# A change to a kernel

A Trainium2 kernel in raw Bass. Each change is traced through the code before it is run; then its result is given, and at the end why.

## The inputs

From the reference program:

~~~python
D_MODEL = 1024
BATCH = 1
SEQ = 1024
DEPTH = 2
DEC_BATCH = 8
DEC_SEQ = 4
PAST_LEN = 2048
PAGE_SIZE = 128
D_MIX = D_MODEL
H_A = 4
W_A = (3 * D_MIX) // 8
DV_A = W_A // H_A
DK_A = DV_A // 2
CHUNK_A = 128
POOL_WINDOWS = (2, 4, 8, 16)
G_B = 4
W_B = D_MIX // 4
CG_B = W_B // G_B
POOL_HIST = 15
DH_C = 64
W_C = D_MIX - W_A - W_B
H_C = W_C // DH_C
Q_BLOCK = 128
D_FF = 4 * D_MODEL
EPS = 1e-6
FGATE_BIAS_C = 3.0
IN_SIZES = (H_A * DK_A, H_A * DK_A, W_A, H_A, H_A, W_A, W_B, W_C, W_C, W_C, H_C)
N_IN = H_A * DK_A * 2 + W_A * 2 + H_A * 2 + W_B + W_C * 3 + H_C
kernel_name = "hymba_mlstm_pool_fox_decode_step"
_drawn_inputs = setup_inputs
def setup_inputs(seed: int = 0) -> dict:
    key = jax.random.key(seed)
    ks = jax.random.split(key, 26)
    f32 = jnp.float32
    def nrm(k, shape, s):
        return jax.random.normal(k, shape, f32) * s
    n_pages = PAST_LEN // PAGE_SIZE
    n_phys = (5 * DEC_BATCH * n_pages + 3) // 4
    page_table = jax.random.permutation(ks[0], n_phys)[:DEC_BATCH * n_pages].reshape(DEC_BATCH, n_pages).astype(jnp.int32)
    off_fa = col_offset(4)
    off_fc = col_offset(10)
    gate_off = jnp.zeros((N_IN,), f32)
    gate_off = gate_off.at[off_fa:off_fa + H_A].set(jnp.linspace(3.0, 6.0, H_A))
    gate_off = gate_off.at[off_fc:off_fc + H_C].set(FGATE_BIAS_C)
    return {
        "x_prompt": nrm(ks[1], (BATCH, SEQ, D_MODEL), 1.0),
        "x_sample": nrm(ks[2], (DEC_BATCH, DEC_SEQ, D_MODEL), 1.0),
        "c_prompt": nrm(ks[3], (BATCH, D_MODEL), 1.0),
        "c_sample": nrm(ks[4], (DEC_BATCH, D_MODEL), 1.0),
        "cache_k": nrm(ks[5], (DEPTH, n_phys, PAGE_SIZE, H_C, DH_C), 1.0),
        "cache_v": nrm(ks[6], (DEPTH, n_phys, PAGE_SIZE, H_C, DH_C), 1.0),
        "cache_logf": jax.nn.log_sigmoid(nrm(ks[7], (DEPTH, n_phys, PAGE_SIZE, H_C), 1.0) + FGATE_BIAS_C),
        "page_table": page_table,
        "state_C": nrm(ks[8], (DEPTH, DEC_BATCH, H_A, DV_A, DK_A), 0.1),
        "state_n": nrm(ks[9], (DEPTH, DEC_BATCH, H_A, DK_A), 0.1),
        "state_m": nrm(ks[10], (DEPTH, DEC_BATCH, H_A), 0.5),
        "state_pool": nrm(ks[11], (DEPTH, DEC_BATCH, POOL_HIST, W_B), 1.0),
        "w_ada": nrm(ks[12], (DEPTH, D_MODEL, 6 * D_MODEL), 0.5 * D_MODEL ** -0.5),
        "b_ada": nrm(ks[13], (DEPTH, 6 * D_MODEL), 0.02),
        "g_norm1": 1.0 + nrm(ks[14], (DEPTH, D_MODEL), 0.05),
        "g_norm2": 1.0 + nrm(ks[15], (DEPTH, D_MODEL), 0.05),
        "w_in": nrm(ks[16], (DEPTH, D_MODEL, N_IN), D_MODEL ** -0.5),
        "b_in": nrm(ks[17], (DEPTH, N_IN), 0.02) + gate_off[None, :],
        "g_head_a": 1.0 + nrm(ks[18], (DEPTH, H_A, DV_A), 0.05),
        "w_pool": nrm(ks[19], (DEPTH, G_B, CG_B, CG_B), CG_B ** -0.5),
        "s_pool": 1.0 + nrm(ks[20], (DEPTH, W_B), 0.1),
        "w_out": nrm(ks[21], (DEPTH, D_MIX, D_MODEL), D_MIX ** -0.5),
        "w_up": nrm(ks[22], (DEPTH, D_MODEL, D_FF), D_MODEL ** -0.5),
        "w_down": nrm(ks[23], (DEPTH, D_FF, D_MODEL), D_FF ** -0.5),
        "g_final": 1.0 + nrm(ks[24], (D_MODEL,), 0.05),
    }
def setup_inputs(seed=0):
    import zlib
    import numpy as np
    out = dict(_drawn_inputs(seed))
    spreads = {}
    factors = {'cache_logf': 4.945, 'g_head_a': 8.0, 's_pool': 3.16}
    for name, (base, spread) in spreads.items():
        noise = np.random.default_rng([zlib.crc32(name.encode()), seed]).standard_normal(out[name].shape)
        drawn = base * np.exp(spread * noise) if base else spread * noise
        out[name] = __import__('jax').numpy.asarray(drawn.astype(out[name].dtype))
    for name, factor in factors.items():
        out[name] = (out[name] * factor).astype(out[name].dtype)
    return out
~~~

## The kernel

This version passes the check below. Parts that the changes do not touch are left out, as marked.

~~~python
import numpy as np
import concourse.bass as bass
from concourse import mybir
from concourse.alu_op_type import AluOpType as ALU
F32, F32R, I32 = mybir.dt.float32, mybir.dt.float32r, mybir.dt.int32
ACT = mybir.ActivationFunctionType
AXX = mybir.AxisListType.X
P = 128
LAYERS, DM, DFF = 2, 1024, 4096
SEQ, NB, NT = 1024, 8, 4
NS = NB * NT
TOK = SEQ + NS
NCH, CW = 3, TOK // 3
KT = DM // P
CH = SEQ // P
TT = CH + 1
HA, DK, DV = 4, 48, 96
HC, DH = 6, 64
HIST = 15
PAGES, PG = 16, 128
PAST = PAGES * PG
# ... lines 22 to 24 left out
QA, KA, OA, VA, U, QC, KC, VC, GT, NF = 0, 2, 4, 7, 10, 12, 15, 18, 21, 22
# ... lines 26 to 32 left out
CONST, NCONST = columns([("ident", P), ("tri", P), ("ones", P), ("head", HC * P), ("pair", 2 * P), ("rep", 32),
                         ("block", NS), ("later", NT), ("batch", NB), ("count", 2 * 16), ("width", 2),
                         ("scale", NF), ("eps", 1)])
PARAM, NPARAM = columns([("b_in", NF), ("b_ada", 48), ("g1", KT), ("g2", KT), ("head", 3), ("pool", 2),
                         ("wpool", 2 * P), ("m0", NB)])
def trunk(nc, xT, cT, consts, params, g_final, w_ada, w_in, w_out, w_ff, state, hist, kT, v, lfT, pages,
# ... lines 39 to 46 left out
    def tile(name, shape, offset, dt=F32):
        made[name] = made.get(name, 0) + 1
        assert made[name] == 1
        return nc.alloc_sbuf_tensor_at(name, shape, dt, offset=offset)
    ROW = TOK * 4
    con = tile("con", [P, NCONST], region(NCONST * 4))
    par = tile("par", [P, NPARAM], region(NPARAM * 4))
    mod = tile("mod", [P, 48, 9], region(48 * 9 * 4))
    cs = tile("cs", [P, KT, 9], region(KT * 9 * 4))
    gfin = tile("gfin", [P, KT], region(KT * 4))
    ptab = tile("ptab", [1, NB * PAGES], region(NB * PAGES * 4), I32)
    aH0, aL0 = region(KT * ROW), region(KT * ROW)
    F0 = region(NF * ROW)
    T0 = region(4 * ROW + 512)
    W0 = region(24576)
    assert T0 == F0 + NF * ROW
    aH = tile("aH", [P, KT, TOK], aH0, F32R)
# ... lines 64 to 69 left out
    raw = [tile(f"raw{s}", [P, KT, P], W0 + 4096 * s) for s in range(2)]
    whi = [tile(f"whi{s}", [P, KT, P], W0 + 4096 * (2 + s), F32R) for s in range(2)]
    wlo = [tile(f"wlo{s}", [P, KT, P], W0 + 4096 * (4 + s), F32R) for s in range(2)]
    wada = [tile(f"wada{s}", [P, KT, 256], W0 + 8192 * s) for s in range(3)]
    work = [tile(f"work{s}", [P, TOK], W0 + ROW * s) for s in range(5)]
    ev = [tile(f"ev{s}", [P, TOK], T0 + ROW * r) for s, r in enumerate((2, 3, 0))]
# ... lines 76 to 82 stand in the diff
    def c(name, rows=P):
        return con[0:rows, CONST[name]]
    def pr(name):
        return par[:, PARAM[name]]
    ident = con[:, CONST["ident"]]
# ... lines 88 to 94 left out
    def chain_on(eng, done, base=0):
        n = [0]
        def link(ins):
            n[0] += 1
            ins.then_inc(done, 1)
            eng.wait_ge(done, base + n[0])
        return link
    i_in, i_sig, i_cs = sem("start_loaded"), sem("start_sigmoid"), sem("start_silu")
    with nc.Block() as block:
        @block.sync
        def _(sp):
            sp.dma_start(cs[:], cT).then_inc(i_in, 16)
            sp.dma_start(con[:], consts).then_inc(i_in, 16)
            sp.dma_start(gfin[:], g_final).then_inc(i_in, 16)
            sp.dma_start(ptab[:], pages).then_inc(i_in, 16)
            sp.dma_start(x[:], xT).then_inc(i_in, 16)
            sp.wait_ge(i_in, 80)
        @block.scalar
        def _(act):
            act.wait_ge(i_in, 80)
            nc.scalar.activation(work[0][:, 0:KT * 9], cs[:].rearrange("p a b -> p (a b)"), ACT.Sigmoid).then_inc(i_sig, 1)
        @block.vector
        def _(dve):
# ... lines 118 to 136 stand in the diff
                        load(i, s)
            @block.tensor
# ... lines 139 to 148 stand in the diff
                with pe.Fori(1, N // 3) as i:
# ... lines 150 to 193 stand in the diff
                    sp.dma_start(x_spill, x[:]).then_inc(spilled, 16)
                    sp.wait_ge(spilled, 16)
            @block.tensor
            def _(pe):
                pe_rms(pe)
            @block.scalar
            def _(act):
                act_rms(act)
                for k in range(KT):
                    t = work[k % 4]
# ... lines 204 to 218 stand in the diff
                    nc.vector.tensor_tensor(aL[:, k, :], work[k % 4][:], aH[:, k, :].bitcast(F32), ALU.subtract).then_inc(low, 1)
                for k in range(KT):
                    t = work[k % 4]
                    if k >= 4:
                        dve.wait_ge(low, k - 3)
                    link(nc.vector.tensor_tensor(t[:], x[:, k, :], rs[:], ALU.mult))
                    s = t[:, SEQ:TOK].rearrange("p (b t) -> p b t", b=NB)
                    link(nc.vector.tensor_tensor(s, s, per_token(mod[:, sc + k, 1:9]), ALU.mult))
                    nc.vector.tensor_tensor(s, s, per_token(mod[:, sh + k, 1:9]), ALU.add).then_inc(scaled, 1)
# ... lines 228 to 230 left out
    def stream(name, l, weights, n_panels):
        s = {"loaded": [sem(f"{name}_loaded{i}") for i in range(2)]}
        for n in ("high", "split", "done", "room", "chain", "chain_in"):
            s[n] = sem(f"{name}_{n}")
# ... lines 235 to 248 left out
                nc.gpsimd.tensor_copy(whi[p][:], raw[p][:]).then_inc(s["high"], 1)
# ... lines 250 to 274 left out
    def projection(l):
        s, sync_part, pool_part = stream("in", l, w_in, NF)
        biased = sem("in_biased")
        with nc.Block() as block:
# ... lines 279 to 281 left out
            def _(pe):
                with pe.Fori(0, NF // 2) as i:
                    for p in range(2):
                        pe.wait_ge(s["split"], 2 * i + p + 1)
                        pe.wait_ge(s["room"], 2 * i + p + 1)
                        panel_product(p, aH, aL).then_inc(s["done"], 1)
            @block.vector
            def _(dve):
                nc.vector.tensor_tensor(pr("b_in"), pr("b_in"), c("scale"), ALU.mult).then_inc(biased, 1)
            @block.scalar
            def _(act):
                act.sem_inc(s["room"], 2)
                act.wait_ge(biased, 1)
                with act.Fori(0, NF // 2) as i:
                    for p in range(2):
                        j = 2 * i + p
                        act.wait_ge(s["done"], j + 1)
                        nc.scalar.activation(F[:, bass.ds(j, 1), :].rearrange("p a (c n) -> p (a c) n", c=NCH), banks(p),
                                             ACT.Identity, scale=con[:, bass.ds(CONST["scale"].start + j, 1)],
                                             bias=par[:, bass.ds(PARAM["b_in"].start + j, 1)]).then_inc(s["room"], 1)
    vA = tile("vA", [P, TT, HA, DV + 1], aH0)
    vC = tile("vC", [P, TT, HC * DH], aH0 + 13984)
# ... lines 304 to 319 left out
    def rows_and_values(l):
        st, sc_, turned, moved, zeroed = (sem(f"rows_{n}") for n in ("store", "chain", "turned", "moved", "zeroed"))
# ... lines 322 to 326 left out
        with nc.Block() as block:
# ... lines 328 to 339 left out
            def _(pool):
                nc.gpsimd.memset(R3[:], 0.0).then_inc(zeroed, 1)
                nc.gpsimd.memset(cols[:], 1.0).then_inc(zeroed, 1)
                nc.gpsimd.memset(vA[:], 1.0).then_inc(zeroed, 1)
                nc.gpsimd.memset(qB[:], 0.0).then_inc(zeroed, 1)
                nc.gpsimd.memset(num[:], 0.0).then_inc(zeroed, 1)
                nc.gpsimd.memset(CT[:], 0.0).then_inc(zeroed, 1)
                for z in qz:
                    nc.gpsimd.memset(z[:], 0.0).then_inc(zeroed, 1)
# ... lines 349 to 374 left out
            def _(act):
                link = chain_on(act, abs_done)
                A = work[2]
# ... lines 378 to 394 left out
                for t in range(TT):
                    n = min(P, TOK - t * P)
                    src = PS[0:n, t // 4, (t % 4) * P:(t % 4 + 1) * P].rearrange("p (r q) -> p r q", r=4)[:, 0:3, 0:HA]
# ... lines 398 to 454 left out
        S = {n: sem(f"mlstm_{n}") for n in names}
        st = sem("mlstm_store")
# ... lines 457 to 540 left out
            def _(pool):
                for u, (ch, n) in enumerate(units):
                    pool.wait_ge(S["exp"], u + 1)
                    v_ = E[u % 2][0:n, :].rearrange("p (h t) -> p h t", h=HA)[:, :, 0:n]
                    nc.gpsimd.affine_select(out=v_, in_=v_, compare_op=ALU.is_ge, fill=0.0, base=0,
                                            pattern=[[0, HA], [1, n]], channel_multiplier=-1).then_inc(S["masked"], 1)
# ... lines 547 to 594 left out
            def _(sp):
                sp.wait_ge(S["state"], CH)
                for e in range(2):
                    sp.dma_start(o_C[bass.ds(l, 1), 64 * e:64 * e + 64].rearrange("a p b n -> (a p) b n"),
                                 CT[64 * e:64 * e + 64].rearrange("p (b e) n -> p b e n", e=2)[:, :, e]).then_inc(st, 16)
                sp.wait_ge(S["state"], CH + 1)
                sp.dma_start(o_Cs[bass.ds(l, 1)].rearrange("a p b n -> (a p) b n"), C0[:]).then_inc(st, 16)
                sp.wait_ge(st, 48)
    def mlstm_out(l):
        chain, squared, rooted, ready, turned, joined = (sem(f"heads_{n}") for n in ("chain", "sum", "root", "ready", "turned", "joined"))
# ... lines 605 to 632 left out
            def _(act):
                act.wait_ge(squared, 1)
                nc.scalar.activation(s2, s0, ACT.Sqrt, scale=1.0 / DV, bias=c("eps")).then_inc(rooted, 1)
# ... lines 636 to 651 left out
    def pooling(l):
        ld, chain, ready, prod, moved, st = (sem(f"pool_{n}") for n in ("loaded", "chain", "ready", "product", "moved", "store"))
        with nc.Block() as block:
            @block.sync
            def _(sp):
                with nc.allow_non_contiguous_dma(reason="rows of 15"):
                    for j in range(2):
                        sp.dma_start(ext[:, j, :, 0:HIST], hist[bass.ds(l, 1), :, j].rearrange("a p b n -> (a p) b n")).then_inc(ld, 16)
                sp.wait_ge(ready, 1)
                sp.dma_start(o_pool[bass.ds(l, 1)].rearrange("a p b n -> (a p) b n"), tail[:]).then_inc(st, 16)
                for j in range(2):
                    sp.dma_start(o_pools[bass.ds(l, 1), :, j].rearrange("a p b n -> (a p) b n"), ext[:, j, :, NT:NT + HIST]).then_inc(st, 16)
                sp.wait_ge(st, 48)
            @block.vector
            def _(dve):
# ... lines 667 to 676 left out
                for j in range(2):
# ... lines 678 to 700 left out
                    dve.sem_inc(prod, 1)
            @block.tensor
            def _(pe):
                for j in range(2):
                    pe.wait_ge(prod, j + 1)
                    for n in range(NCH):
                        last = nc.tensor.matmul(PS[:, 3 * j + n, 0:CW], par[:, PARAM["wpool"]][:, j * P:(j + 1) * P],
                                                ubar[:, j, n * CW:(n + 1) * CW], start=True, stop=True)
                    last.then_inc(moved, 1)
            @block.scalar
            def _(act):
# ... lines 712 to 717 stand in the diff
    fo = F0
    Otok = tile("Otok", [P, HC * DH], fo)
    stats = tile("stats", [P, 3, 2], fo + 1536)
    Frow = tile("Frow", [P, SEQ], fo + 2048)
    onesr = tile("onesr", [P, SEQ], fo + 2048 + 4096)
    def fox_prompt(l):
        S = {n: sem(f"fox_{n}") for n in ("chain", "frow", "fb", "qk", "t", "exp", "turn", "pt", "pv", "o", "oturn", "omoved")}
        units = [(qb, h) for qb in range(CH) for h in range(HC)]
# ... lines 726 to 731 stand in the diff
                for h in range(HC):
                    for n in range(2):
                        i = 2 * h + n
                        if i >= 4:
                            pe.wait_ge(S["fb"], i - 3)
                        nc.tensor.matmul(PS[:, i % 4, :], con[0:HC, CONST["head"]][:, h * P:(h + 1) * P], Frow[0:HC, n * 512:(n + 1) * 512],
                                         start=True, stop=True).then_inc(S["turn"], 1)
                pe.wait_ge(S["fb"], 2 * HC)
# ... lines 740 to 784 left out
            def _(dve):
# ... lines 786 to 789 left out
                for i in range(NU + 2):
                    if i < NU:
# ... lines 792 to 797 left out
                        nc.vector.tensor_tensor_reduce(out=Trow[i % 2][:, 0:n], in0=Fb[:, h, 0:n], in1=PS[:, b:b + 2, :].rearrange("p a n -> p (a n)")[:, 0:n],
                                                       scale=1.0, scalar=3.0e38, op0=ALU.add, op1=ALU.min,
                                                       accum_out=stats[:, 0, i % 2:i % 2 + 1]).then_inc(S["t"], 1)
# ... lines 801 to 810 left out
            def _(act):
                for i in range(2 * HC):
                    act.wait_ge(S["turn"], i + 1)
                    nc.scalar.activation(Fb[:, i // 2, (i % 2) * 512:(i % 2 + 1) * 512], PS[:, i % 4, :], ACT.Copy).then_inc(S["fb"], 1)
                for i in range(NU + 4):
                    if i < NU:
# ... lines 817 to 821 left out
                        nc.scalar.activation(Trow[i % 2][:, 0:n], Trow[i % 2][:, 0:n], ACT.Exp, scale=-1.0,
                                             bias=stats[:, 0, i % 2:i % 2 + 1], accum_out=inv[i % 4][:]).then_inc(S["exp"], 1)
                    if 0 <= i - 1 < NU:
                        u = i - 1
                        n = units[u][0] + 1
                        act.wait_ge(S["turn"], 2 * HC + u + 1)
                        if u >= 2:
                            act.wait_ge(S["pv"], u - 1)
                        for a in range((n + 3) // 4):
                            m = min(4, n - 4 * a)
                            last = nc.scalar.activation(PT[u % 2][:, 4 * a:4 * a + m, :],
                                                        PS[:, 4 + a, 0:m * P].rearrange("p (k n) -> p k n", k=m), ACT.Copy)
                        last.then_inc(S["pt"], 1)
                    if 0 <= i - 4 < NU and units[i - 4][1] == HC - 1:
                        qb = units[i - 4][0]
                        act.wait_ge(S["oturn"], qb + 1)
# ... lines 838 to 913 stand in the diff
                    last.then_inc(S["newf"], 1)
                    for b in range(4):
                        for j in range(3):
                            t0 = SEQ + (4 * g + b) * NT
                            last = nc.tensor.matmul(PS[32 * b:32 * b + 32, 7, 0:NT], Qb[:, 4 * g + b, j, :], F[:, KC + j, t0:t0 + NT],
                                                    start=j == 0, stop=j == 2, skip_group_check=True)
                    last.then_inc(S["snew"], 1)
                    for qd in range(QUADS):
# ... lines 922 to 933 stand in the diff
                        if g or a >= 2:
# ... lines 935 to 963 stand in the diff
                        h = 2 * j + e
                        last = nc.vector.tensor_copy(Qb[r, :, j, h * NT:(h + 1) * NT], F[r, QC + j, SEQ:TOK].rearrange("p (b t) -> p b t", b=NB))
# ... lines 966 to 1001 stand in the diff
                            r = slice(64 * e, 64 * e + 64)
                            src = PS[r, 5, j * P:(j + 1) * P].rearrange("p (b n) -> p b n", b=4)[:, :, h * NT:(h + 1) * NT]
                            last = nc.vector.tensor_copy(mix[r, 5 + j, SEQ + 16 * g:SEQ + 16 * g + 16].rearrange("p (b t) -> p b t", b=4), src)
# ... lines 1005 to 1019 stand in the diff
        with nc.Block() as block:
            @block.sync
            def _(sp):
                sp.dma_start(x[:], x_spill).then_inc(reload, 16)
                sync_part(sp)
            block.gpsimd(pool_part)
            @block.tensor
            def _(pe):
                pe.wait_ge(split, KT)
                with pe.Fori(0, KT // 2) as i:
                    for p in range(2):
                        pe.wait_ge(s["split"], 2 * i + p + 1)
                        pe.wait_ge(s["room"], 2 * i + p + 1)
                        panel_product(p, aH, aL).then_inc(s["done"], 1)
            @block.scalar
            def _(act):
                for k in range(KT):
                    nc.scalar.activation(aH[:, k, :], mix[:, k, :], ACT.Copy).then_inc(high, 1)
                act.sem_inc(s["room"], 2)
                evacuate(act, s, used, [(KT // 2, 0, ACT.Copy)], None)
            @block.vector
            def _(dve):
                for k in range(KT):
                    dve.wait_ge(high, k + 1)
# ... lines 1044 to 1052 left out
        for pairs, first, func in runs:
# ... lines 1054 to 1059 left out
    def mlp(l):
        s, sync_part, pool_part = stream("ff", l, w_ff, 2 * KT * FF_GROUPS)
        used, hidden, c2 = (sem(f"ff_{n}") for n in ("used", "hidden", "hidden_chain"))
        with nc.Block() as block:
# ... lines 1064 to 1079 left out
            def _(act):
                act.sem_inc(s["room"], 2)
                with act.Fori(0, FF_GROUPS) as g:
                    evacuate(act, s, used, [(KT // 2, 0, ACT.Relu), (KT // 2, KT, ACT.Copy)], g)
            @block.vector
            def _(dve):
                dve.sem_inc(used, 2)
                with dve.Fori(0, FF_GROUPS) as g:
                    with dve.Fori(0, KT // 2) as i:
                        for p in range(2):
# ... lines 1090 to 1099 left out
                            dve.sem_inc(used, 1)
                    with dve.Fori(0, KT // 2) as i:
                        for p in range(2):
                            j = 2 * i + p
                            dve.wait_ge(s["room"], 16 * g + KT + j + 3)
                            link = chain_on(dve, s["chain"], (KT * g + j) * 2)
                            add_residual(link, ev[p], G2, j, used)
    def final(l):
# ... lines 1108 to 1114 stand in the diff
            @block.scalar
            def _(act):
                act_rms(act)
# ... lines 1118 to 1124 stand in the diff
                        dve.wait_ge(stored, 16 * (k - 3))
                    nc.vector.scalar_tensor_tensor(work[k % 4][:], x[:, k, :], gfin[:, k:k + 1], rs[:], ALU.mult, ALU.mult).then_inc(ready, 1)
            @block.sync
            def _(sp):
                for k in range(KT):
# ... lines 1130 to 1136 stand in the diff
             "rows": rows_and_values, "mlstm": mlstm, "mlstm_out": mlstm_out, "pooling": pooling, "fox_prompt": fox_prompt,
             "fox_sample": fox_sample, "out": out_projection, "norm2": lambda l: normalise(l, "norm2", SC2, SH2, False),
             "mlp": mlp}[stage](l)
        with nc.Block() as block:
            @block.sync
# ... lines 1142 to 1147 stand in the diff
FINAL = True
RUN_LAYERS = LAYERS
def tiles_of(a, n_out):
    L, i, o = a.shape
# ... lines 1152 to 1194 left out
def kernel(**a):
# ... lines 1196 to 1198 left out
    L = LAYERS
# ... lines 1200 to 1206 left out
    params = np.zeros((L, P, NPARAM), np.float32)
# ... lines 1208 to 1256 left out
    lf = r["o_lf"].transpose(0, 2, 1)
# ... lines 1258 to 1264 left out
~~~

## The check

Each version is built for the chip and then run in the instruction-level simulator with its race detector on. The run must end, and the outputs must be finite and agree with the reference within bounds. A version can fail by a data race, a semaphore race, a deadlock, NaN or inf, wrong values, a read of memory that it has not written, or a refusal by the build. The simulator fills memory that was never written with NaN and refuses most reads of bytes that still belong to an earlier tile.

## Change 1, to the kernel above

~~~diff
--- before.py
+++ after.py
@@ -76,7 +76,10 @@
     res = tile("res", [P, NB, NT], T0 + 4 * ROW)
     PS = nc.alloc_psum_tensor("PS", [P, 8, 512], F32)
     sems = []
+    cleared = []
     def sem(name):
+        if cleared:
+            return cleared.pop()
         s = nc.alloc_semaphore(name)
         sems.append(s)
         return s
@@ -118,19 +121,21 @@
             dve.wait_ge(i_sig, 1)
             flat = cs[:].rearrange("p a b -> p (a b)")
             nc.vector.tensor_tensor(flat, flat, work[0][:, 0:KT * 9], ALU.mult).then_inc(i_cs, 1)
+    first = len(sems)
+    modrow = tile("modrow", [9, 6 * DM], F0 + KT * ROW)
     def modulation(l):
         loaded = [sem(f"ada_loaded{s}") for s in range(3)]
-        done, moved, lp = sem("ada_done"), sem("ada_moved"), sem("ada_params")
+        done, moved, lp, turned, chain = sem("ada_done"), sem("ada_moved"), sem("ada_params"), sem("ada_turned"), sem("ada_chain")
         N = 24
         with nc.Block() as block:
             @block.sync
             def _(sp):
-                sp.dma_start(par[:], params[bass.ds(l, 1)].rearrange("a p n -> (a p) n")).then_inc(lp, 16)
                 def load(i, s):
                     sp.dma_start(wada[s][:], w_ada[bass.ds(l * N + 3 * i + s, 1)].rearrange("a p k n -> (a p) k n"))\
                         .then_inc(loaded[s], 16)
                 for s in range(3):
                     load(0, s)
+                sp.dma_start(par[:], params[bass.ds(l, 1)].rearrange("a p n -> (a p) n")).then_inc(lp, 16)
                 with sp.Fori(1, N // 3) as i:
                     for s in range(3):
                         sp.wait_ge(done, 3 * i + s - 2)
@@ -139,10 +144,8 @@
             def _(pe):
                 def panel(i, s):
                     pe.wait_ge(loaded[s], 16 * i + 16)
-                    for n in range(2):
-                        for k in range(KT):
-                            last = nc.tensor.matmul(PS[:, 2 * s + n, 0:9], wada[s][:, k, n * P:(n + 1) * P], cs[:, k, :],
-                                                    start=k == 0, stop=k == KT - 1)
+                    for k in range(KT):
+                        last = nc.tensor.matmul(PS[0:9, s, 0:256], cs[:, k, :], wada[s][:, k, :], start=k == 0, stop=k == KT - 1)
                     last.then_inc(done, 1)
                 for s in range(3):
                     panel(0, s)
@@ -150,44 +153,58 @@
                     for s in range(3):
                         pe.wait_ge(moved, 3 * i + s - 2)
                         panel(i, s)
+                pe.wait_ge(moved, N)
+                for t in range(48):
+                    last = nc.tensor.transpose(PS[:, 3, 9 * t:9 * t + 9], modrow[:, t * P:(t + 1) * P], ident[0:9, 0:9])
+                last.then_inc(turned, 1)
+            @block.scalar
+            def _(act):
+                with act.Fori(0, N // 3) as i:
+                    for s in range(3):
+                        act.wait_ge(done, 3 * i + s + 1)
+                        nc.scalar.activation(modrow[:, bass.ds((3 * i + s) * 256, 256)], PS[0:9, s, 0:256], ACT.Copy).then_inc(moved, 1)
             @block.vector
             def _(dve):
+                link = chain_on(dve, chain)
                 dve.wait_ge(lp, 16)
-                with dve.Fori(0, N // 3) as i:
-                    for s in range(3):
-                        dve.wait_ge(done, 3 * i + s + 1)
-                        t = bass.ds(6 * i + 2 * s, 2)
-                        b = pr("b_ada")[:, t].rearrange("p (a o) -> p a o", o=1).to_broadcast([P, 2, 9])
-                        nc.vector.tensor_tensor(mod[:, t, :], PS[:, 2 * s:2 * s + 2, 0:9], b, ALU.add).then_inc(moved, 1)
-                dve.wait_ge(moved, N)
+                dve.wait_ge(turned, 1)
+                b = pr("b_ada").rearrange("p (a o) -> p a o", o=1).to_broadcast([P, 48, 9])
+                link(nc.vector.tensor_tensor(mod[:], PS[:, 3, 0:48 * 9].rearrange("p (a b) -> p a b", b=9), b, ALU.add))
                 for sc, g in ((SC1, "g1"), (SC2, "g2")):
                     m = mod[:, sc:sc + KT, :]
                     b = pr(g).rearrange("p (a o) -> p a o", o=1).to_broadcast([P, KT, 9])
-                    nc.vector.scalar_tensor_tensor(m, m, 1.0, b, ALU.add, ALU.mult).then_inc(moved, 1)
-                dve.wait_ge(moved, N + 2)
-    def rms(name, block, out):
-        squared, summed, rooted = sem(f"{name}_squared"), sem(f"{name}_summed"), sem(f"{name}_rooted")
+                    link(nc.vector.scalar_tensor_tensor(m, m, 1.0, b, ALU.add, ALU.mult))
+    def rms(name, out):
+        squared, summed, rooted = [sem(f"{name}_squared{e}") for e in range(2)], sem(f"{name}_summed"), sem(f"{name}_rooted")
+        def square_part(eng, e):
+            for k in range(e, KT, 2):
+                if k >= 2:
+                    eng.wait_ge(summed, k - 1)
+                if e:
+                    nc.vector.tensor_tensor(ev[1][:], x[:, k, :], x[:, k, :], ALU.mult).then_inc(squared[1], 1)
+                else:
+                    nc.scalar.activation(ev[0][:], x[:, k, :], ACT.Square).then_inc(squared[0], 1)
         def act_part(act):
-            for k in range(KT):
-                if k >= 2:
-                    act.wait_ge(summed, k - 1)
-                nc.scalar.activation(ev[k % 2][:], x[:, k, :], ACT.Square).then_inc(squared, 1)
+            square_part(act, 0)
             act.wait_ge(summed, KT)
             nc.scalar.activation(three(out), banks(0), ACT.Sqrt, bias=c("eps")).then_inc(rooted, 1)
+        def dve_part(dve):
+            square_part(dve, 1)
+            dve.wait_ge(rooted, 1)
         def pe_part(pe):
             for k in range(KT):
-                pe.wait_ge(squared, k + 1)
+                pe.wait_ge(squared[k % 2], k // 2 + 1)
                 for n in range(NCH):
                     last = nc.tensor.matmul(PS[:, n, 0:CW], c("ones"), ev[k % 2][:, n * CW:(n + 1) * CW],
                                             start=k == 0, stop=k == KT - 1)
                 last.then_inc(summed, 1)
-        return act_part, pe_part, rooted
+        return act_part, pe_part, dve_part
     def normalise(l, name, sc, sh, spill):
         chain, scaled, modded, high = (sem(f"{name}_{n}") for n in ("chain", "scaled", "modded", "high"))
         spilled, low = sem(f"{name}_spilled"), sem(f"{name}_low")
         rs = ev[2]
         with nc.Block() as block:
-            act_rms, pe_rms, rooted = rms(name, block, rs[:])
+            act_rms, pe_rms, dve_rms = rms(name, rs[:])
             if spill:
                 @block.sync
                 def _(sp):
@@ -204,15 +221,12 @@
                     act.wait_ge(scaled, k + 1)
                     nc.scalar.activation(t[:, 0:SEQ], t[:, 0:SEQ], ACT.Identity, scale=mod[:, sc + k, 0:1],
                                          bias=mod[:, sh + k, 0:1]).then_inc(modded, 1)
-            @block.gpsimd
-            def _(pool):
-                for k in range(KT):
-                    pool.wait_ge(modded, k + 1)
-                    nc.gpsimd.tensor_copy(aH[:, k, :], work[k % 4][:]).then_inc(high, 1)
+                    act.wait_ge(modded, k + 1)
+                    nc.scalar.activation(aH[:, k, :], t[:], ACT.Copy).then_inc(high, 1)
             @block.vector
             def _(dve):
                 link = chain_on(dve, chain)
-                dve.wait_ge(rooted, 1)
+                dve_rms(dve)
                 link(nc.vector.reciprocal(rs[:], rs[:]))
                 def take_low(k):
                     dve.wait_ge(high, k + 1)
@@ -712,6 +726,20 @@
                 for j in range(2):
                     act.wait_ge(moved, j + 1)
                     nc.scalar.activation(three(mix[:, 3 + j, :]), banks(j), ACT.Identity, scale=par[:, PARAM["pool"]][:, j:j + 1])
+    LFW = PAST + NT
+    LF = [tile(f"LF{g}", [P, LFW], F0 + 10304 + 8256 * g) for g in range(2)]
+    KR, KEARLY = 7, 3
+    Kp = [tile(f"Kp{i}", [P, 3, 4, PG], F0 + 26816 + 6144 * i if i < KEARLY else W0 + 6144 * (i - KEARLY)) for i in range(KR)]
+    past_zero, past_lf, past_k = sem("past_zero"), [sem(f"past_lf{g}") for g in range(2)], [sem(f"past_k{i}") for i in range(KR)]
+    def four_pages(eng, n):
+        _, pages_ = nc.values_load_multi_w_load_instructions(ptab[0:1, n:n + 4], engines=[mybir.EngineType.SP if eng is nc.sync else mybir.EngineType.Activation],
+                                                             min_val=0, max_val=kT.shape[1] - 1)
+        return pages_
+    def load_keys(sp, l, ki):
+        g, qd, b = ki // 16, ki // 4 % 4, ki % 4
+        for k, page in enumerate(four_pages(sp, (4 * g + b) * PAGES + qd * 4)):
+            sp.dma_start(Kp[ki % KR][:, :, k, :], kT[bass.ds(l, 1), bass.ds(page, 1)].rearrange("a c p j n -> (a c p) j n"))\
+                .then_inc(past_k[ki % KR], 16)
     Fb = tile("Fb", [P, HC, SEQ], W0)
     Trow = [tile(f"Trow{s}", [P, SEQ], T0 + ROW + 4096 * s) for s in range(2)]
     PT = [tile("PT0", [P, CH, P], T0 + ROW + 8192), tile("PT1", [P, CH, P], small0)]
@@ -726,6 +754,23 @@
         NU = len(units)
         hp = lambda h: slice(64 * (h % 2), 64 * (h % 2) + 64)
         with nc.Block() as block:
+            @block.gpsimd
+            def _(pool):
+                for g in range(2):
+                    nc.gpsimd.memset(LF[g][:], 0.0).then_inc(past_zero, 1)
+            @block.sync
+            def _(sp):
+                sp.wait_ge(past_zero, 2)
+                for n in range(NB):
+                    for q in range(PAGES // 4):
+                        for k, page in enumerate(four_pages(sp, n * PAGES + 4 * q)):
+                            src = lfT[bass.ds(l, 1), bass.ds(page, 1)].rearrange("a c h (o n) -> (a c h) o n", o=1).to_broadcast([HC, NT, PG])
+                            r, at_ = 32 * (n % 4), (4 * q + k) * PG
+                            sp.dma_start(LF[n // 4][r:r + HC * NT, at_:at_ + PG], src).then_inc(past_lf[n // 4], 16)
+                for ki in range(KEARLY):
+                    load_keys(sp, l, ki)
+                for g in range(2):
+                    sp.wait_ge(past_lf[g], 16 * 64)
             @block.tensor
             def _(pe):
                 pe.wait_ge(S["frow"], 1)
@@ -838,76 +883,45 @@
                         nc.scalar.activation(mix[:, 5:8, qb * P:(qb + 1) * P], PS[:, 7, 0:384].rearrange("p (j n) -> p j n", j=3), ACT.Copy)\
                             .then_inc(S["omoved"], 1)
     inv = [tile(f"rowsum{i}", [P, 1], fo + 1536 + 64 + 32 * i) for i in range(4)]
-    LFW = PAST + NT
-    LF = tile("LF", [P, LFW], T0 + ROW)
-    fo2 = F0
-    Sc = tile("Sc", [P, LFW], fo2)
-    PTs = tile("PTs", [P, PAGES, P], fo2 + 8256)
-    ones2 = tile("ones2", [P, LFW], fo2 + 8256 + 8192)
-    Qb = tile("Qb", [P, NB, 3, 32], fo2 + 8256 + 8192 + 8256)
-    PN = tile("PN", [P, NS], fo2 + 27776)
-    PTn = tile("PTn", [NS, P], fo2 + 27776 + 128)
-    Os = tile("Os", [P, HC * DH], fo2 + 27776 + 640)
-    st5 = tile("st5", [P, 8], fo2 + 27776 + 640 + 1536)
-    Sn = tile("Sn", [P, NT], fo2 + 27776 + 640 + 1536 + 64)
-    assert 27776 + 640 + 1536 + 128 <= 10 * ROW
-    KR = 4
-    Kp = [tile(f"Kp{i}", [P, 3, 4, PG], W0 + 6144 * i) for i in range(KR)]
-    VRN = 8
-    Vp = [tile(f"Vp{i}", [PG, HC * DH], fo2 + 30336 + 1536 * i) for i in range(VRN)]
-    assert 30336 + 1536 * VRN <= 10 * ROW + 2 * ROW
+    PTs = [tile("PTs0", [P, PAGES, P], T0 + ROW), tile("PTs1", [P, PAGES, P], aH0)]
+    Qb = tile("Qb", [P, NB, 3, 32], F0)
+    PN = tile("PN", [P, NS], F0 + 3072)
+    PTn = [tile(f"PTn{g}", [NS, P], F0 + 3200 + 512 * g) for g in range(2)]
+    Os = tile("Os", [P, HC * DH], F0 + 4224)
+    st5 = [tile(f"st{g}", [P, 8], F0 + 5760 + 32 * g) for g in range(2)]
+    Sn = tile("Sn", [P, NT], F0 + 5824)
+    onecol = tile("onecol", [P, 1], F0 + 5856)
+    vplaces = [F0 + 5888 + 1536 * i for i in range(2)] + [F0 + 26816 + 3 * 6144 + 1536 * i for i in range(3)] + \
+              [T0 + ROW + 8192 + 1536 * i for i in range(3)] + [aH0 + 8192 + 1536 * i for i in range(3)]
+    VRN = len(vplaces)
+    Vp = [tile(f"Vp{i}", [PG, HC * DH], a_) for i, a_ in enumerate(vplaces)]
     def fox_sample(l):
-        S = {n: sem(f"past_{n}") for n in ("chain", "q", "lf", "f", "kdone", "t", "exp", "zero", "turn", "moved", "pn", "vdone", "o", "back", "out", "newf", "newp", "fnew", "snew")}
-        kl = [sem(f"past_k{i}") for i in range(KR)]
+        S = {n: sem(f"past_{n}") for n in ("chain", "q", "kdone", "t", "least", "exp", "turn", "moved", "pn", "vdone", "o", "back",
+                                           "out", "newf", "newread", "snew", "oturn")}
         vl = [sem(f"past_v{i}") for i in range(VRN)]
         NG, QUADS = 2, PAGES // 4
-        kunits = [(g, qd, b) for g in range(NG) for qd in range(QUADS) for b in range(4)]
-        vunits = [(g, b, pg) for g in range(NG) for b in range(4) for pg in range(PAGES)]
+        NK, NV = NG * QUADS * 4, NG * PAGES * 4
         with nc.Block() as block:
             @block.sync
             def _(sp):
-                ki = vi = 0
-                for g in range(NG):
-                    if g:
-                        sp.wait_ge(S["exp"], g)
-                    else:
-                        sp.wait_ge(S["zero"], 1)
-                    for b in range(4):
-                        for pg in range(PAGES):
-                            n = (4 * g + b) * PAGES + pg
-                            page = sp.value_load(ptab[0:1, n:n + 1], min_val=0, max_val=kT.shape[1] - 1)
-                            src = lfT[bass.ds(l, 1), bass.ds(page, 1)].rearrange("a c h (o n) -> (a c h) o n", o=1).to_broadcast([HC, NT, PG])
-                            sp.dma_start(LF[32 * b:32 * b + HC * NT, pg * PG:(pg + 1) * PG], src).then_inc(S["lf"], 16)
-                    for qd in range(QUADS):
-                        for b in range(4):
-                            if ki >= KR:
-                                sp.wait_ge(S["kdone"], ki - KR + 1)
-                            for k in range(4):
-                                n = (4 * g + b) * PAGES + qd * 4 + k
-                                page = sp.value_load(ptab[0:1, n:n + 1], min_val=0, max_val=kT.shape[1] - 1)
-                                sp.dma_start(Kp[ki % KR][:, :, k, :], kT[bass.ds(l, 1), bass.ds(page, 1)].rearrange("a c p j n -> (a c p) j n"))\
-                                    .then_inc(kl[ki % KR], 16)
-                            ki += 1
-                    for b in range(4):
-                        for pg in range(PAGES):
-                            if vi >= VRN:
-                                sp.wait_ge(S["vdone"], vi - VRN + 1)
-                            n = (4 * g + b) * PAGES + pg
-                            page = sp.value_load(ptab[0:1, n:n + 1], min_val=0, max_val=kT.shape[1] - 1)
-                            sp.dma_start(Vp[vi % VRN][:], v[bass.ds(l, 1), bass.ds(page, 1)].rearrange("a c p n -> (a c p) n")).then_inc(vl[vi % VRN], 16)
-                            vi += 1
-            @block.gpsimd
-            def _(pool):
-                nc.gpsimd.memset(LF[:], 0.0).then_inc(S["zero"], 1)
-                nc.gpsimd.memset(PN[:], 0.0).then_inc(S["zero"], 1)
+                for ki in range(KEARLY, NK):
+                    if ki >= KR:
+                        sp.wait_ge(S["kdone"], ki - KR + 1)
+                    load_keys(sp, l, ki)
+            def load_values(act, first, n):
+                for vi in range(first, min(first + n, NV)):
+                    if vi >= VRN:
+                        act.wait_ge(S["vdone"], vi - VRN + 1)
+                    g, pg, b = vi // 64, vi // 4 % 16, vi % 4
+                    at_ = (4 * g + b) * PAGES + pg
+                    page = act.value_load(ptab[0:1, at_:at_ + 1], min_val=0, max_val=kT.shape[1] - 1)
+                    act.dma_start(Vp[vi % VRN][:], v[bass.ds(l, 1), bass.ds(page, 1)].rearrange("a c p n -> (a c p) n")).then_inc(vl[vi % VRN], 16)
             @block.tensor
             def _(pe):
-                ki = vi = 0
                 pe.wait_ge(S["q"], 1)
                 for g in range(NG):
                     if g:
-                        pe.wait_ge(S["fnew"], g)
-                        pe.wait_ge(S["back"], g)
+                        pe.wait_ge(S["newread"], g)
                     for b in range(4):
                         last = nc.tensor.matmul(PS[32 * b:32 * b + 32, 6, 0:NT], con[0:HC, CONST["rep"]],
                                                 LC[0:HC, SEQ + (4 * g + b) * NT:SEQ + (4 * g + b + 1) * NT], start=True, stop=True, skip_group_check=True)
@@ -922,12 +936,13 @@
                         if g * QUADS + qd >= 2:
                             pe.wait_ge(S["t"], g * QUADS + qd - 1)
                         for b in range(4):
-                            pe.wait_ge(kl[ki % KR], 64 * (ki // KR + 1))
+                            ki = (g * QUADS + qd) * 4 + b
+                            pe.wait_ge(past_k[ki % KR], 64 * (ki // KR + 1))
                             for j in range(3):
                                 last = nc.tensor.matmul(PS[32 * b:32 * b + 32, qd % 2, :], Qb[:, 4 * g + b, j, :],
                                                         Kp[ki % KR][:, j].rearrange("p k n -> p (k n)"), start=j == 0, stop=j == 2, skip_group_check=True)
                             last.then_inc(S["kdone"], 1)
-                            ki += 1
+                for g in range(NG):
                     pe.wait_ge(S["exp"], g + 1)
                     pe.wait_ge(S["pn"], g + 1)
                     for a in range(4):
@@ -935,29 +950,36 @@
                             pe.wait_ge(S["moved"], 5 * g + max(a - 1, 0))
                         for k in range(4):
                             pg = 4 * a + k
-                            last = nc.tensor.transpose(PS[:, 2 + a % 2, k * P:(k + 1) * P], Sc[:, pg * PG:(pg + 1) * PG], ident)
+                            last = nc.tensor.transpose(PS[:, 2 + a % 2, k * P:(k + 1) * P], LF[g][:, pg * PG:(pg + 1) * PG], ident)
                         last.then_inc(S["turn"], 1)
                     pe.wait_ge(S["moved"], 5 * g + 3)
                     nc.tensor.transpose(PS[0:NS, 2, 0:P], PN[:], ident).then_inc(S["turn"], 1)
+                for g in range(NG):
                     pe.wait_ge(S["moved"], 5 * g + 5)
+                    if g:
+                        pe.wait_ge(S["out"], g)
+                    for pg in range(PAGES):
+                        for b in range(4):
+                            vi = (g * PAGES + pg) * 4 + b
+                            pe.wait_ge(vl[vi % VRN], 16 * (vi // VRN + 1))
+                            nc.tensor.matmul(PS[32 * b:32 * b + 32, 4, 0:HC * DH], PTs[g][:, pg, 32 * b:32 * b + 32], Vp[vi % VRN][:],
+                                             start=pg == 0, stop=False, skip_group_check=True).then_inc(S["vdone"], 1)
                     for b in range(4):
-                        out = PS[32 * b:32 * b + 32, 4, 0:HC * DH]
-                        for pg in range(PAGES):
-                            pe.wait_ge(vl[vi % VRN], 16 * (vi // VRN + 1))
-                            nc.tensor.matmul(out, PTs[:, pg, 32 * b:32 * b + 32], Vp[vi % VRN][:], start=pg == 0, stop=False, skip_group_check=True)\
-                                .then_inc(S["vdone"], 1)
-                            vi += 1
-                        last = nc.tensor.matmul(out, PTn[:, 32 * b:32 * b + 32], vC[0:NS, CH, :], start=False, stop=True, skip_group_check=True)
+                        last = nc.tensor.matmul(PS[32 * b:32 * b + 32, 4, 0:HC * DH], PTn[g][:, 32 * b:32 * b + 32], vC[0:NS, CH, :],
+                                                start=False, stop=True, skip_group_check=True)
                     last.then_inc(S["o"], 1)
                     pe.wait_ge(S["out"], g + 1)
+                    if g:
+                        pe.wait_ge(S["back"], g)
                     for j in range(3):
                         last = nc.tensor.transpose(PS[:, 5, j * P:(j + 1) * P], Os[:, j * P:(j + 1) * P], ident)
-                    last.then_inc(S["newp"], 1)
+                    last.then_inc(S["oturn"], 1)
             @block.vector
             def _(dve):
                 link = chain_on(dve, S["chain"])
+                link(nc.vector.memset(onecol[:], 1.0))
+                link(nc.vector.memset(PN[:], 0.0))
                 link(nc.vector.memset(Qb[:], 0.0))
-                link(nc.vector.memset(ones2[:], 1.0))
                 for j in range(3):
                     for e in range(2):
                         r = slice(64 * e, 64 * e + 64)
@@ -966,36 +988,39 @@
                 last.then_inc(S["q"], 1)
                 dve.wait_ge(S["q"], 1)
                 for g in range(NG):
-                    dve.wait_ge(S["lf"], 16 * 64 * (g + 1))
+                    L_, t_ = LF[g], st5[g]
                     dve.wait_ge(S["newf"], g + 1)
-                    link(nc.vector.tensor_copy(LF[:, PAST:], PS[:, 6, 0:NT]))
-                    link(nc.vector.tensor_tensor_scan(LF[:], ones2[:], LF[:], 0.0, ALU.mult, ALU.add))
+                    link(nc.vector.tensor_copy(L_[:, PAST:], PS[:, 6, 0:NT]))
+                    link(nc.vector.tensor_tensor_scan(L_[:], onecol[:].to_broadcast([P, LFW]), L_[:], 0.0, ALU.mult, ALU.add))
+                    dve.wait_ge(S["snew"], g + 1)
+                    link(nc.vector.tensor_tensor(Sn[:], L_[:, PAST:], PS[:, 7, 0:NT], ALU.add))
+                    dve.sem_inc(S["newread"], 1)
+                    link(nc.vector.tensor_tensor_reduce(out=L_[:, PAST:], in0=Sn[:], in1=c("later"), scale=1.0, scalar=3.0e38,
+                                                        op0=ALU.add, op1=ALU.min, accum_out=t_[:, 4:5]))
+                    for qd in range(QUADS):
+                        dve.wait_ge(S["kdone"], 4 * (g * QUADS + qd + 1))
+                        r = L_[:, qd * 512:(qd + 1) * 512]
+                        nc.vector.tensor_tensor_reduce(out=r, in0=r, in1=PS[:, qd % 2, :], scale=1.0, scalar=3.0e38, op0=ALU.add, op1=ALU.min,
+                                                       accum_out=t_[:, qd:qd + 1]).then_inc(S["t"], 1)
+                    dve.wait_ge(S["t"], QUADS * (g + 1))
+                    nc.vector.tensor_reduce(t_[:, 5:6], t_[:, 0:5], axis=AXX, op=ALU.min).then_inc(S["least"], 1)
+                for g in range(NG):
+                    dve.wait_ge(S["exp"], g + 1)
                     if g:
                         dve.wait_ge(S["turn"], 5 * g)
-                    dve.wait_ge(S["snew"], g + 1)
-                    link(nc.vector.tensor_tensor(Sn[:], LF[:, PAST:], PS[:, 7, 0:NT], ALU.add))
-                    dve.sem_inc(S["fnew"], 1)
-                    link(nc.vector.tensor_tensor_reduce(out=Sc[:, PAST:], in0=Sn[:], in1=c("later"), scale=1.0, scalar=3.0e38,
-                                                        op0=ALU.add, op1=ALU.min, accum_out=st5[:, 4:5]))
-                    for qd in range(QUADS):
-                        dve.wait_ge(S["kdone"], 4 * (g * QUADS + qd + 1))
-                        nc.vector.tensor_tensor_reduce(out=Sc[:, qd * 512:(qd + 1) * 512], in0=LF[:, qd * 512:(qd + 1) * 512], in1=PS[:, qd % 2, :],
-                                                       scale=1.0, scalar=3.0e38, op0=ALU.add, op1=ALU.min,
-                                                       accum_out=st5[:, qd:qd + 1]).then_inc(S["t"], 1)
-                    dve.wait_ge(S["t"], QUADS * (g + 1))
-                    nc.vector.tensor_reduce(st5[:, 5:6], st5[:, 0:5], axis=AXX, op=ALU.min).then_inc(S["f"], 1)
-                    dve.wait_ge(S["exp"], g + 1)
-                    if g:
                         link(nc.vector.memset(PN[:, 0:16], 0.0))
                     for b in range(4):
                         r = slice(32 * b, 32 * b + 32)
                         t0 = (4 * g + b) * NT
-                        link(nc.vector.tensor_copy(PN[r, t0:t0 + NT], Sc[r, PAST:]))
+                        link(nc.vector.tensor_copy(PN[r, t0:t0 + NT], LF[g][r, PAST:]))
                     dve.sem_inc(S["pn"], 1)
-                    link(nc.vector.reciprocal(st5[:, 7:8], st5[:, 6:7]))
+                    link(nc.vector.reciprocal(st5[g][:, 7:8], st5[g][:, 6:7]))
+                for g in range(NG):
                     dve.wait_ge(S["o"], g + 1)
-                    nc.vector.tensor_scalar(Os[:], PS[:, 4, 0:HC * DH], st5[:, 7:8], None, ALU.mult).then_inc(S["out"], 1)
-                    dve.wait_ge(S["newp"], g + 1)
+                    if g:
+                        dve.wait_ge(S["oturn"], g)
+                    nc.vector.tensor_scalar(Os[:], PS[:, 4, 0:HC * DH], st5[g][:, 7:8], None, ALU.mult).then_inc(S["out"], 1)
+                    dve.wait_ge(S["oturn"], g + 1)
                     for j in range(3):
                         for e in range(2):
                             h = 2 * j + e
@@ -1005,15 +1030,16 @@
                     last.then_inc(S["back"], 1)
             @block.scalar
             def _(act):
-                act.wait_ge(S["zero"], 2)
+                load_values(act, 0, VRN)
                 for g in range(NG):
-                    act.wait_ge(S["f"], g + 1)
-                    nc.scalar.activation(Sc[:], Sc[:], ACT.Exp, scale=-1.0, bias=st5[:, 5:6], accum_out=st5[:, 6:7]).then_inc(S["exp"], 1)
+                    act.wait_ge(S["least"], g + 1)
+                    nc.scalar.activation(LF[g][:], LF[g][:], ACT.Exp, scale=-1.0, bias=st5[g][:, 5:6], accum_out=st5[g][:, 6:7]).then_inc(S["exp"], 1)
                     for a in range(4):
                         act.wait_ge(S["turn"], 5 * g + a + 1)
-                        nc.scalar.activation(PTs[:, 4 * a:4 * a + 4, :], PS[:, 2 + a % 2, :].rearrange("p (k n) -> p k n", k=4), ACT.Copy).then_inc(S["moved"], 1)
+                        nc.scalar.activation(PTs[g][:, 4 * a:4 * a + 4, :], PS[:, 2 + a % 2, :].rearrange("p (k n) -> p k n", k=4), ACT.Copy).then_inc(S["moved"], 1)
                     act.wait_ge(S["turn"], 5 * g + 5)
-                    nc.scalar.activation(PTn[:], PS[0:NS, 2, 0:P], ACT.Copy).then_inc(S["moved"], 1)
+                    nc.scalar.activation(PTn[g][:], PS[0:NS, 2, 0:P], ACT.Copy).then_inc(S["moved"], 1)
+                load_values(act, VRN, NV)
     def out_projection(l):
         s, sync_part, pool_part = stream("out", l, w_out, KT)
         reload, high, split, used = (sem(f"out_{n}") for n in ("x", "mix_high", "mix_split", "used"))
@@ -1108,7 +1134,7 @@
         chain, scaled, stored, ready = (sem(f"final_{n}") for n in ("chain", "scaled", "stored", "ready"))
         rs = ev[2]
         with nc.Block() as block:
-            act_rms, pe_rms, rooted = rms("final", block, rs[:])
+            act_rms, pe_rms, dve_rms = rms("final", rs[:])
             @block.tensor
             def _(pe):
                 pe_rms(pe)
@@ -1118,7 +1144,7 @@
             @block.vector
             def _(dve):
                 link = chain_on(dve, chain)
-                dve.wait_ge(rooted, 1)
+                dve_rms(dve)
                 link(nc.vector.reciprocal(rs[:], rs[:]))
                 for k in range(KT):
                     if k >= 4:
@@ -1130,7 +1156,6 @@
                     sp.wait_ge(ready, k + 1)
                     sp.dma_start(y[:, k, :], work[k % 4][:]).then_inc(stored, 16)
                     sp.wait_ge(stored, 16 * (k + 1))
-    first = len(sems)
     with nc.Fori(0, RUN_LAYERS) as l:
         for stage in STAGES:
             {"modulation": modulation, "norm1": lambda l: normalise(l, "norm1", SC1, SH1, True), "projection": projection,
@@ -1142,6 +1167,7 @@
             def _(sp):
                 used = [s.num for s in sems[first:]]
                 sp.sem_clear(range(min(used), max(used) + 1))
+    cleared.extend(sems[first:])
     if FINAL:
         final(0)
 STAGES = ("modulation", "norm1", "projection", "rows", "mlstm", "mlstm_out", "pooling", "fox_prompt", "fox_sample", "out", "norm2", "mlp")
~~~

### Trace

1. The hunks in order.
 - `sem()` hands out names from `cleared` once it is filled.
 - `first` moves up; `modrow` is new at F0+KT*ROW.
 - Modulation now makes [9,256] panels in banks 0 to 2. ACT copies them to `modrow`, 48 transposes go to bank 3, and DVE adds the bias.
 - `rms` splits the squares between ACT (`ev[0]`) and DVE (`ev[1]`), with two `squared` semaphores.
 - `normalise` writes `aH` on ACT instead of Pool.
 - New `LF[2]`, seven `Kp`, and global `past_zero`, `past_lf`, `past_k`.
 - `fox_prompt` gains Pool memsets and SP loads.
 - `fox_sample` is split into three phases. `PTs`, `PTn` and `st5` are doubled, eleven `Vp` slots are loaded from ACT, and `PN` is cleared on DVE.
 - `final` uses the new `rms`; `cleared.extend` follows the layer loop.

2. Modulation, first, middle and last trips. Panel u=3i+s goes to bank s. For u=0,1,2 there is no wait on `moved`. For i=1,s=0 PE waits `moved`>=1, so ACT has read bank 0; at u=23 it waits 21, the copy of u=20 from bank 2. ACT writes columns 256u to 256u+255, ending at 6144, the width of `modrow`. PE waits `moved`>=24 and transposes t=0..47 into 9t..9t+8, ending at 432 of the bank's 512 words. Column block t=2u+n matches the old `mod` index. Each transpose stands alone, so its flag clearing loses no partial sum. DVE waits `turned` and `lp`, and links its three writes. Operands: `cs[:, k, :]` gives 9 output rows, and `ident[0:9, 0:9]` fits the 9-row input.

3. Does `modrow` overwrite live data? It spans F0+33792 to F0+58368, within the 22 rows of F (92928 bytes). `x` must survive modulation, and its tile line is left out. No printed line puts `x` beyond the first eight rows, so no fault can be shown here.

4. `rms`. ACT does k=0,2,4,6 and waits `summed` 1,3,5. DVE does k=1,3,5,7 and waits 2,4,6. Each wait is k-1, which covers the matmul of k-2, the last reader of that `ev`. PE waits `squared[k%2]` >= k//2+1: 1,1,2,2 up to 4,4. Each semaphore has one incrementing engine. `dve_rms` ends on `rooted`, which guards the reciprocal of `rs`.

5. `aH` on ACT. `act.wait_ge(modded, k + 1)` separates the Identity write from the copy on the same engine. The sample columns come from DVE and were covered by `scaled`. The next overwrite of `work[k%4]` waits `low`, which follows `high`. ScalarE writes the same F32R tile in `out_projection`, so the operand is legal.

6. Space in F in bytes: Qb 0–3072, PN to 3200, PTn to 4224, Os to 5760, st to 5824, Sn 5824–5840, onecol 5856–5860, Vp0–1 5888–8960. LF covers 10304–26816 (8208 used of each 8256), Kp0–2 26816–45248, Vp2–4 45248–49856. QC starts at 12*4224=50688, so the live fox rows are untouched. In `fox_prompt`, `onesr` ends at 10240, below LF. Rows QA to U lie below 50688 and belong to finished stages.

7. Other places. Kp3–6 fill W0's 24576 bytes and are loaded only in `fox_sample`, after `Fb`. PTs0 is T0+4224..12416 and Vp5–7 run to T0+17024. `res` lies at T0+16896..17024, so Vp7 covers it. Is `res` live then? Its printed size is a per-token scratch; its users are left out, and the printed residual calls come in the later stages. PTs1 and Vp8–10 occupy aH0..12800, under the dead `vA` and below `vC` at 13984. The place of `LC` is left out.

8. Early loads. SP waits `past_zero`>=2 before writing LF. Each g gets 4*16 DMAs, 1024 in all, and SP waits exactly 1024 for both before the block ends, which orders DVE's later reads. Rows 24–31 of each quadrant stay zero. Columns 2048..2051 come from PS bank 6. The three key units still in flight are guarded by `past_k`.

9. Keys. ki=0..6 use fresh slots; ki=7 waits `kdone`>=1; ki=31 waits 25. PE waits 64*(ki//7+1), and the next generation starts only after the previous one was consumed, so increments do not mix. (g,qd,b) decodes identically on both sides. Score bank unit u waits `t`>=u-1, the reader of u-2. Banks 6 and 7 for g=1 wait `newread`, incremented after linked reads of both.

10. Does the phase split cycle? PE finishes all 32 key units needing only SP and DVE's first loop, which has no `exp` wait. ACT does Exp 0 and waits `turn`; DVE gives `pn` 1 after `exp` 1. PE transposes group 0, ACT moves to 5 and does Exp 1. DVE waits `turn`>=5 before clearing PN's first 16 columns, then gives `pn` 2. For g=1,a=0, PE waits `moved`>=5, so bank 2 is free. Nothing there waits on value loads beyond the first 11. The order runs through.

11. Values. `load_values(act, 0, VRN)` issues 0..10; the second call runs 11..127. vi=11 waits `vdone`>=1 and vi=127 waits 117. PE's vi=(g*16+pg)*4+b matches the loader. The four sums in bank 4 are now open together: does one start clear another's sum? Each b owns partitions 32b to 32b+31, and the Trainium skill's PSUM page limits the clear to the bank × the written quadrants, so they are independent. Group 1 starts after `out` 1.

12. Output. DVE writes Os for g=1 after `oturn` 1; PE reuses bank 5 after `back` 1. `st5[g]` keeps each reciprocal apart. The reduce with out=in0 is elementwise at one address, and both accumulators go elsewhere. `onecol` is written and linked before the scan broadcasts it.

13. Semaphores. `first` excludes only the start group, so `past_*` are cleared each layer. `final` takes names after the last clear, at zero, and its chains count from zero. About 150 names result by rough count, with some lists left out; the core has 256, of which some are reserved.

14. `four_pages` picks the register engine by `eng is nc.sync`. Every call passes `sp`; whether that is the same object is builder behaviour not printed, and a small risk.

15. Weighing: no fault followed to an end. The riskiest new access is LF and Kp filling during `fox_prompt`; it closes by the offsets of step 6 and `sp.wait_ge(past_lf[g], 16 * 64)`. Remaining doubt is hidden placements and the page-load call. The forecast is a pass.

Verdict before the run: it passes the check (chance of passing: 77 in 100).

### Result

The version passed the check.

## Why change 1 passed

A near version failed with a data race:

~~~text
RaceCondition: Single-core race (core 0)
WRITE(LF0_137) without proper synchronization with prior op WRITE(LF0_137) which is Pool instruction #277, but this WRITE is only synchronized with Pool instructions through #276. The current op is SDMA packets on HWDGE queue of SP (qSPDynamicHW) engines 0,1,2,3,4,5 (#458 on engine 0).
Prior Instruction I-2160 :  PL Memset out=[dt.float32@LF0_137_set:[[2052, 128], [1, 2052]]] mode=Const constant=0  update:S[past_zero]++1
[cut]
~~~

From that version to this one:

~~~diff
--- before.py
+++ after.py
@@ -122,4 +122,5 @@
             flat = cs[:].rearrange("p a b -> p (a b)")
             nc.vector.tensor_tensor(flat, flat, work[0][:, 0:KT * 9], ALU.mult).then_inc(i_cs, 1)
+    first = len(sems)
     modrow = tile("modrow", [9, 6 * DM], F0 + KT * ROW)
     def modulation(l):
@@ -1156,5 +1157,4 @@
                     sp.dma_start(y[:, k, :], work[k % 4][:]).then_inc(stored, 16)
                     sp.wait_ge(stored, 16 * (k + 1))
-    first = len(sems)
     with nc.Fori(0, RUN_LAYERS) as l:
         for stage in STAGES:
~~~

The easiest thing to break is the reset of the semaphores made outside the stage functions: `past_zero`, `past_lf` and `past_k`. They are allocated once, before the layer loop is built, while `fox_prompt` waits on absolute values such as `sp.wait_ge(past_zero, 2)` in each of two layers.

The loop ends with `sp.sem_clear(...)` over `sems[first:]`. With `first = len(sems)` placed before `modulation`, that slice includes these ten names, so each layer starts them at zero.

The near version takes `first` just before the loop, after they were allocated, and leaves them out of the clear. In layer two `past_zero` would still hold 2, so SP passes its wait before Pool has cleared `LF[0]`. The message shows this: an SP DMA writes `LF0_137`, ordered only through Pool #276, while the memset that updates `past_zero` is #277. That the pair falls in layer two is likely; the message does not name the layer.

By the same code, `past_lf` and `past_k` would also hold old totals, so their waits would pass early. That was not run as a separate failure.

The deciding rule comes from the code: a wait for an absolute count needs its semaphore back at zero before each pass of the loop. The message confirms it.

The trace in hindsight. The forecast was right. Step 13 decided it: "`past_*` are cleared each layer", which follows from the new place of `first`. Step 15 named the LF fill as the riskiest access but credited the offsets and the `past_lf` wait. The offsets do not depend on the clear, but that wait, like the wait on `past_zero`, works only with it.

Steps 3 and 7 rested on unprinted placements or uses of `x`, `LC` and `res`, step 13 on a rough semaphore count, and step 14 on builder behaviour. The pass settles these doubts for the build and the simulator: the engine selection built, the semaphores fitted, and no overlap spoiled the checked outputs. It settles nothing about the chip.

To carry over. When a change moves semaphores out of a per-layer function so that two stages share them, check that the end-of-layer clear still covers them. Take the second layer by hand, starting each absolute wait from the value the first layer left.
